# A change to a kernel

A Trainium2 kernel in raw Bass. Each change is traced through the code before it is run; then its result is given, and at the end why.

## The inputs

From the reference program:

~~~python
D_MODEL = 1024
BATCH = 1
SEQ = 512
DEPTH = 2
HEAD_DIM = 64
N_Q_HEADS = 12
N_KV_HEADS_A = 4
N_MEM_HEADS = 4
N_MEM = 256
MIX_WIDTH = (N_Q_HEADS + N_MEM_HEADS) * HEAD_DIM
W_IN_A = (N_Q_HEADS + 2 * N_KV_HEADS_A + N_MEM_HEADS) * HEAD_DIM
W_IN_B = (3 * N_Q_HEADS + N_MEM_HEADS) * HEAD_DIM
WINDOW = 128
BLOCK = 128
GRID_W = 64
NA_ROWS_MAX = 8
NA_COLS = 16
D_FF = -(-8 * D_MODEL // (3 * 256)) * 256
N_LAYERS_A = (DEPTH + 1) // 2
N_LAYERS_B = DEPTH // 2
EPS = 1e-6
NEG_INF = -1e30
N_META = 16
D_CONV = 512
CONV_A_WIDTH = 3
DN_HEADS = 4
DN_HEAD_DIM = 128
DN_DIM = DN_HEADS * DN_HEAD_DIM
DN_CONV_WIDTH = 4
DN_CHUNK = 64
D_MIX = D_CONV + DN_DIM
IN_DIM = 3 * D_CONV + 4 * DN_DIM + 2 * DN_HEADS
SWA_HEADS = 16
SWA_KV_HEADS = 4
SWA_HEAD_DIM = 64
SWA_WINDOW = 128
SWA_BLOCK = 128
D_FF_2 = 2816
FFN_CONV_WIDTH = 3
N_EVEN = (DEPTH + 1) // 2
N_ODD = DEPTH // 2
_drawn_inputs = setup_inputs
def setup_inputs(seed=0):
    out = dict(first_inputs(seed))
    for name, value in second_inputs(seed + 1).items():
        if name != "x":
            out[name + "_2"] = value
    return out
def setup_inputs(seed=0):
    import zlib
    import numpy as np
    out = dict(_drawn_inputs(seed))
    spreads = {}
    factors = {'norm_mix': 3.776,
     'norm_mem': 8.0,
     'sink_a': 78.351,
     'dn_norm_w_2': 3.446,
     'swa_q_norm_w_2': 8.0,
     'swa_k_norm_w_2': 8.0,
     'swa_sinks_2': 8.0}
    for name, (base, spread) in spreads.items():
        noise = np.random.default_rng([zlib.crc32(name.encode()), seed]).standard_normal(out[name].shape)
        drawn = base * np.exp(spread * noise) if base else spread * noise
        out[name] = __import__('jax').numpy.asarray(drawn.astype(out[name].dtype))
    for name, factor in factors.items():
        out[name] = (out[name] * factor).astype(out[name].dtype)
    return out
~~~

## The kernel

This version passes the check below. Parts that the changes do not touch are left out, as marked.

~~~python
import math
from contextlib import ExitStack, contextmanager
import concourse.bass as bass
from concourse import mybir
P = 128
D = 1024
DT = D // P
META = 16
SEQ = 512
TOK = META + SEQ
HALF = TOK // 2
MEM = 256
HD = 64
FF_T = 2816 // P
FF_G = 2
FF_J = FF_T // FF_G
UP, DOWN = DT, FF_J
EPS = 1e-6
NEG = -1e30
RING = 2
BANK = 512
KEY_STEP = P + META
N_NORM = 10
L0_PAIRS = [(0, 3), (1, 4), (2, 5), (6, 9), (7, 10), (8, 11)]
L3_PAIRS = [(0, 4), (1, 5), (2, 6), (3, 7), (8, 12), (9, 13), (10, 14), (11, 15)]
RPB_R, RPB_C, GRID = 15, 31, 64
# ... lines 27 to 32 stand in the diff
SILU_SET = "silu_and_others"
class Stage:
    def __init__(self, kind, slab0, pair0, tile0, tn0, ffn0, col0, val0, h, blk=None, pre=None, post=None, to=None,
                 nf=None, nv=None, nt=None, blocks=None, bias=None, sink=None, qt=None, kt=None, group=None, y=None,
                 layer=None, conv=None, y2=None, what=None, n=None):
        self.kind, self.blk, self.layer = kind, blk, layer
        self.slab0, self.pair0 = slab0, pair0
        self.tile0, self.tn0, self.ffn0, self.col0, self.val0 = tile0, tn0, ffn0, col0, val0
        self.h, self.to, self.pre, self.post = h, to, pre, post
# ... lines 42 to 51 left out
def plan():
# ... lines 53 to 75 left out
    def tail(gain, blk, layer, conv, following, mixed=False):
# ... lines 77 to 83 left out
        for _ in range(FF_G):
# ... lines 85 to 101 left out
        s_blocks.append(dict(q=META + P * b, nq=P, keys=[(KEY_STEP * (b - 1), P + KEY_STEP)],
                             chunks=[(0, P, b - 1), (KEY_STEP, P, b), (P, META, 4)], bias="band"))
# ... lines 104 to 120 left out
    tail(7, 2, 0, True, (8, 2))
    proj(4, 2, 2)
    out[-1].what = "qk"
# ... lines 124 to 126 left out
    out[-1].mixed = True
    slabs(MIXED, UP)
    c["tn"] += MIXED
    tail(9, 2, 1, True, None, True)
    out[-1].gate, out[-1].used = 3, 1
    return out, kinds
CHUNKS = [(0, META)] + [(META + P * b, P) for b in range(4)]
# ... lines 134 to 157 stand in the diff
    ALU, ACT, AX = mybir.AluOpType, mybir.ActivationFunctionType, mybir.AxisListType
    stages, kinds = plan()
    n_slabs = len(kinds)
    ctx = ExitStack()
    with ctx:
        def sb(name, shape, dt=f32):
            return ctx.enter_context(nc.sbuf_tensor(name, shape, dt))
# ... lines 165 to 171 left out
        ident, ones, halves, tri = (cst[:, i * P:(i + 1) * P] for i in range(4))
# ... lines 173 to 185 left out
        rows = sb("rows", [P, 12 + 16 + 8])
# ... lines 187 to 195 left out
        def region(name, words):
            at = nc.sbuf_base
# ... lines 198 to 210 left out
        small = region("small", 13664)
        h_at, wide_at = [0, WIDE], [2 * DT * TOK, 0]
        h_hi, h_lo, act_hi, act_lo, qk, val, y_sb = [], [], [], [], [], [], []
# ... lines 214 to 233 left out
        v_f = small("v_f", [P, 2, TOK])
        s_sb = small("s_sb", [P, 2, 2, 514], f32, 3584)
        p_t = small("p_t", [P, 2, 2, 4, P])
        n_max = small("n_max", [P, 2, 2])
        p_sum = small("p_sum", [P, 2, 2])
        p_inv = small("p_inv", [P, 2, 2])
        p_rec = small("p_rec", [P, 2, P])
        q_hi, q_lo = (small(n, [P, 2, TOK], f32r) for n in ("q_hi", "q_lo"))
        k_hi, k_lo = (small(n, [P, 2, 4 * KEY_STEP], f32r) for n in ("k_hi", "k_lo"))
        v_st = small("v_st", [P, 2, 5, P])
        sq = small("sq", [P, 2, TOK], f32, 7400)
        root = small("root", [P, 2, TOK])
        normed_o = small("normed_o", [P, 2, TOK])
        gated = small("gated", [P, TOK], f32, 4096)
        prod = small("prod", [P, TOK])
        padded = small("padded", [P, 2, 3 + TOK])
        rstd_sq = small("rstd_sq", [P, TOK], f32, 10600)
# ... lines 251 to 267 stand in the diff
        gate, beta = sb("gate", [P, 5, DN_H]), sb("beta", [P, 5, DN_H])
        dcol, dlast, ea = (sb(n, [P, DN_H]) for n in ("dcol", "dlast", "ea"))
        elasts = sb("elast", [P, 3, DN_H])
        w_ba = sb("w_ba", [P, DT, 8])
        w_ba_hi, w_ba_lo = sb("w_ba_hi", [P, DT, 8], f32r), sb("w_ba_lo", [P, DT, 8], f32r)
        ps = ctx.enter_context(nc.psum_tensor("ps", [P, 8 * BANK], f32))
# ... lines 274 to 287 left out
        def quad(k, n):
            return ps[:, k * BANK:k * BANK + DN_H * n].rearrange("p (h n) -> p h n", h=DN_H)
# ... lines 290 to 315 left out
        ba_done, ba_dve, ba_act, gate_made = sem("ba_done"), sem("ba_dve"), sem("ba_act"), sem("gate_made")
# ... lines 317 to 319 left out
        d_sem = {(part, engine): sem(f"{part}_{engine}") for part in ("pre", "levels", "tail")
                 for engine in ("pe", "dve", "act", "pool")}
        stored = sem("stored")
        N_FIRST, N_LOADS = 2, 6
        META_T, SEQ_T = slice(0, META), slice(META, TOK)
# ... lines 325 to 331 left out
            if n > 1:
                with loop(1, n) as i:
                    body(i)
        class Chunk:
            def __init__(self, c):
                self.c, (self.t0, self.n) = c, CHUNKS[c]
# ... lines 338 to 343 stand in the diff
            def after(self, engine, part, maker, name):
                engine.wait_ge(d_sem[part, maker], dn_at[part, maker, self.c, name])
        def rounds():
            for r in range(-1, len(CHUNKS) + 1):
                for i in range(PIECES):
                    mid = Chunk(r) if 0 <= r < len(CHUNKS) else None
                    here = mid if mid and i < len(mid.levels) else None
                    old = Chunk(r - 1) if r >= 1 else None
                    new = Chunk(r + 1) if r + 1 < len(CHUNKS) else None
                    yield here, mid, old, new, i
        class Pair:
            def __init__(self, st, g, pos):
# ... lines 356 to 359 left out
                self.nq, self.n = self.c["nq"], sum(n for _, n in self.c["keys"])
# ... lines 361 to 392 left out
        def _(sp):
# ... lines 394 to 400 left out
            sp.dma_start(rows[:, 0:12], d["sink_a"].partition_broadcast(P)).then_inc(loaded, 16)
            sp.dma_start(rows[:, 12:28], d["sink_b"].partition_broadcast(P)).then_inc(loaded, 16)
            sp.dma_start(rows[:, 28:36], d["dn_rows"].partition_broadcast(P)).then_inc(loaded, 16)
            sp.dma_start(w_ba[:, :, :], d["w_ba"].rearrange("(m p) t -> p m t", p=P)).then_inc(loaded, 16)
            def load_slabs(q, s, size, src, at):
                sp.wait_ge(lo_done, 2 * (2 * q + s - 1))
                sp.dma_start(raw[:, s, 0:size * P], src[at]).then_inc(raw_full[s], 16)
            at, seen = RING, {UP: RING, DOWN: 0}
            def stream(upto):
                nonlocal at
                upto = min(upto, n_slabs)
                while at < upto:
# ... lines 413 to 416 left out
                    src, first, q0 = d["slabs8" if size == UP else "slabs11"], seen[size], at // 2
# ... lines 418 to 421 left out
                    at = end
            def load_bias(st, i):
# ... lines 424 to 435 left out
                for h in range(2):
                    for r in range(2):
                        src = d["rpb"]
                        off = (2 * i + h) * (RPB_R * RPB_W) + (1 - r) * RPB_W
# ... lines 440 to 442 left out
            for n, st in enumerate(stages):
                if st.kind == "even":
                    stream(st.slab0)
                    sp.wait_ge(y_lo_ready, st.pair0)
                    sp.dma_start(dn_cst[:, :], d["dn_consts"]).then_inc(loaded, 16)
# ... lines 448 to 462 left out
        def _(pool):
            def split_lo(q, s, size, parts=(0, 1)):
                for n, (a, b) in enumerate(((0, size // 2), (size // 2, size))):
# ... lines 466 to 468 left out
                    nc.gpsimd.tensor_tensor(w_lo[:, s, a * P:b * P], raw[:, s, a * P:b * P],
                                            w_hi[:, s, a * P:b * P].bitcast(f32), ALU.subtract).then_inc(lo_done, 1)
            at = 0
            def streamed(upto):
                nonlocal at
                at = upto
            def stream(upto):
                nonlocal at
                upto = min(upto, n_slabs)
                while at < upto:
# ... lines 479 to 485 left out
                    at = end
            def prepare(st):
# ... lines 488 to 504 left out
                def stage_k(i):
                    if st.mixed:
                        read_before(i, s_done)
                        at = i // st.group + st.kt
# ... lines 509 to 606 left out
            def gated_split(st, m):
# ... lines 608 to 611 left out
                nc.gpsimd.tensor_tensor(h_lo[st.h][:, m, :], conv_y[:, m, :], h_hi[st.h][:, m, :].bitcast(f32),
                                        ALU.subtract).then_inc(gated_lo, 1)
            def head_split(st):
                for j in range(4):
                    pool.wait_ge(head_hi, j + 1)
                    nc.gpsimd.tensor_tensor(h_lo[st.h][:, 4 + j, :], normed_o[:, j % 2, :],
                                            h_hi[st.h][:, 4 + j, :].bitcast(f32), ALU.subtract).then_inc(head_lo, 1)
            def delta(st):
# ... lines 620 to 630 stand in the diff
                                past = Chunk(here.c - 1)
# ... lines 632 to 642 stand in the diff
                            old.after(pool, "tail", "pe", "o")
# ... lines 644 to 654 stand in the diff
            for n, st in enumerate(stages):
                if st.kind == "delta":
                    stream(st.slab0)
                    delta(st)
                if st.kind == "tn" and st.what == "head":
                    head_split(st)
# ... lines 661 to 668 left out
        def _(act):
            def split_hi(q, s, size=UP, parts=(0, 1)):
# ... lines 671 to 752 left out
            def attend(st):
                off = 1 if st.sink is None else 0
                def probs(p, h):
                    act.wait_ge(max_ready, 2 * p.count + h + 1)
# ... lines 757 to 762 left out
                def turned(p, h):
                    cs = p.c["chunks"]
                    full = sum(1 for ch in cs if ch[1] == P)
                    act.wait_ge(pt_done, 2 * p.count + h + 1)
                    if counted(p.count - 1):
                        act.wait_ge(pv_done, p.count - 1)
# ... lines 769 to 776 left out
                def turned_both(p):
                    act.wait_ge(pt_done, 2 * p.count + 2)
                    act.wait_ge(pv_done, p.count - 1)
# ... lines 780 to 783 left out
                    nc.scalar.activation(p_t[0:META, p.slot, :, p.full, 0:p.nq],
                                         bank(6 + p.slot)[0:META, 2 * P:4 * P].rearrange("p (h n) -> p h n", h=2)[:, :, 0:p.nq],
                                         ACT.Copy).then_inc(pt_ready[0], 1)
# ... lines 787 to 790 left out
                def hidden(p):
                    if p.b == 4 and p.tile < MIXED:
                        w = Hidden(st, p.tile)
                        act.wait_ge(acc_free[w.s], w.q + 1)
                        nc.scalar.activation(head_sq[:, w.s, :], qk[st.h][:, w.tile, :], ACT.Square).then_inc(tn_sq, 1)
# ... lines 796 to 804 left out
                def spread(p):
                    act.wait_ge(inv_ready, p.count + 1)
                    if counted(p.count - 1):
                        act.wait_ge(pv_done, p.count - 1)
                    nc.scalar.activation(p_rec[0:p.nq, p.slot, :].rearrange("p (h n) -> p h n", h=2),
                                         p_inv[0:p.nq, p.slot, :].unsqueeze(2).to_broadcast([p.nq, 2, HD]),
                                         ACT.Copy).then_inc(rec_ready, 1)
                def move_y(p):
                    act.wait_ge(pv_done, p.count + 1)
                    if counted(p.count - 1):
                        act.wait_ge(y_lo_ready, p.count - 1)
                    nc.scalar.activation(y_sb[st.h][:, p.slot, 0:p.nq], bank(6 + p.slot)[:, 0:p.nq], ACT.Copy)\
                        .then_inc(y_moved, 1)
                def y_hi(p):
                    act.wait_ge(y_ready, p.count + 1)
                    nc.scalar.activation(outputs(st)[0][:, st.y + p.tile, p.q], y_sb[st.h][:, p.slot, 0:p.nq],
                                         ACT.Copy).then_inc(y_hi_ready, 1)
# ... lines 822 to 885 left out
            def even(st):
# ... lines 887 to 906 left out
                nc.scalar.activation(dn_s[:, 1, :, :], ba[:, :, 0:DN_H], ACT.Exp, scale=-1.0).then_inc(ba_act, 1)
# ... lines 908 to 925 left out
            def heads_norm(st):
                _, _, scale = tn_segments(st)
# ... lines 928 to 946 left out
            def tile_norm(st):
                buf, segs, scale = tn_segments(st)
                done = st.tn0
                for start, n, _ in segs:
                    def body(i):
# ... lines 952 to 964 left out
                        for s in range(RING):
                            act.wait_ge(head_ready, 2 * i + s + 1)
                            nc.scalar.activation(h_hi[st.h][:, 4 + 2 * i + s, :], normed_o[:, s, :], ACT.Copy)\
                                .then_inc(head_hi, 1)
                    act.wait_ge(d_sem["tail", "act"], dn_at["tail", "act", len(CHUNKS) - 1, "o"])
                    peeled(act.Fori, n // 2, body)
                    done += n
            def delta():
                def spread_gate(k):
                    nc.scalar.activation(gb[0:k.n, :, :], gate[:, k.c, :][0:k.n].unsqueeze(2).to_broadcast([k.n, DN_H, P]),
# ... lines 975 to 981 stand in the diff
                        k.after(act, "tail", "pe", "vn")
                        nc.scalar.activation(v_new[0:k.n, :, :], quad(7, P)[0:k.n], ACT.Copy, scale=-1.0).then_inc(done, 1)
                    if i == 4:
                        k.after(act, "tail", "pe", "o")
                        nc.scalar.activation(qkv[:, 8:12, k.tok], quad(3, k.n), ACT.Copy).then_inc(done, 1)
                def pre(k, i):
                    n, done = k.n, d_sem["pre", "act"]
                    if i == 0:
                        k.after(act, "pre", "dve", "dlast")
                        nc.scalar.activation(k.erow[:, :, 0:n], quad(0, n), ACT.Exp).then_inc(done, 1)
                        nc.scalar.activation(k.elast[0:n, :], dlast[0:n, :], ACT.Exp).then_inc(done, 1)
                    if i == 1:
                        nc.scalar.activation(e_m[k.sq4], diff[k.sq4], ACT.Abs).then_inc(done, 1)
                        k.after(act, "pre", "act", "abs")
# ... lines 996 to 1005 stand in the diff
                spread_gate(Chunk(0))
                for here, _, old, new, i in rounds():
                    if here:
                        level(here, here.levels[i])
                    if old:
                        tail(old, i)
                    if new:
                        pre(new, i)
            for st in stages:
                if st.kind == "memkv":
                    memkv(st)
                elif st.kind == "proj":
                    first_pair(st)
                    if st.what == "qk":
# ... lines 1020 to 1035 left out
        def _(pe):
# ... lines 1037 to 1042 left out
            def slab(q, s, blk, hi, lo, nb=UP, made=None, at=0):
                begin(q, s)
                for k in range(nb):
                    if k == nb // 2:
                        second_half(q, s)
                    if made is not None:
                        pe.wait_ge(made, at + k + 1)
# ... lines 1050 to 1143 left out
            def attend(st):
                def scores(p):
                    if p.b == 0:
                        pe.wait_ge(qk_staged, p.tile + (st.tile0 + 1))
                    if counted(p.count - 1):
                        pe.wait_ge(max_ready if st.bias else p_ready, 2 * p.count - (1 if st.mixed else 2))
# ... lines 1150 to 1159 left out
                def turn(p):
                    for h in range(2):
                        u = 2 * p.count + h
                        pe.wait_ge(p_ready, u + 1)
                        if counted(p.count):
                            pe.wait_ge(pt_ready[h], p.count)
                        for j, (col, n, _) in enumerate(p.c["chunks"]):
                            last = nc.tensor.transpose(bank(4 + h)[0:n, j * P:j * P + p.nq],
                                                       s_sb[0:p.nq, p.slot, h, 1 + col:1 + col + n],
                                                       ident[0:p.nq, 0:p.nq])
                        last.then_inc(pt_done, 1)
                def turn_both(p):
                    pe.wait_ge(p_ready, 2 * p.count + 2)
                    pe.wait_ge(pt_ready[0], p.count)
                    pe.wait_ge(y_ready, p.count - 1)
# ... lines 1175 to 1207 left out
                def values(p):
# ... lines 1209 to 1211 left out
                    if counted(p.count - 1):
                        pe.wait_ge(y_ready, p.count - 1)
                    cs = p.c["chunks"]
                    for h in range(1 if st.mixed else 2):
                        pe.wait_ge(pt_ready[h], p.count + 1)
# ... lines 1217 to 1224 left out
                    pe.wait_ge(rec_ready, p.count + 1)
                    nc.tensor.transpose(out[:, P:P + p.nq],
                                        p_rec[0:p.nq, p.slot, :],
                                        ident[0:p.nq, 0:p.nq]).then_inc(pv_done, 1)
# ... lines 1229 to 1248 left out
            def ffn(st):
                hi, lo, a_hi, a_lo = h_hi[st.h], h_lo[st.h], act_hi[st.h], act_lo[st.h]
                for g in range(FF_G):
# ... lines 1252 to 1257 left out
                    for s in range(RING):
                        slab(q0 + FF_J, s, st.used, a_hi, a_lo, nb=DOWN, made=act_ready,
                             at=st.ffn0 * FF_T + g * FF_J)
# ... lines 1261 to 1284 left out
            def tile_norm(st):
                buf, segs, _ = tn_segments(st)
                done = st.tn0
                for _, n, _ in segs:
# ... lines 1289 to 1296 left out
            def delta(st):
                def heads(out, lhs, rhs):
                    for h in range(DN_H):
                        last = nc.tensor.matmul(out[:, h, :], lhs(h), rhs(h), start=True, stop=True)
                    return last
                def turn(out, src, n):
# ... lines 1303 to 1335 stand in the diff
                        for h in range(DN_H):
                            nc.tensor.matmul(quad(3, P)[0:n, h, :], k_era[:, h, 0:n], state[:, h, :],
                                             start=True, stop=False)
                            last = nc.tensor.matmul(quad(3, P)[0:n, h, :], qkv[:, 8 + h, k.tok], neg_ident[:, :],
                                                    start=False, stop=True)
                        last.then_inc(done, 1)
                    if i == 1:
                        turn(quad(2, P)[0:n], lambda h: qkv[:, 4 + h, k.tok], P).then_inc(done, 1)
# ... lines 1344 to 1350 stand in the diff
                            nc.tensor.matmul(quad(3, n)[:, h, :], state[:, h, :], q_era[:, h, 0:n], start=True, stop=False)
                            last = nc.tensor.matmul(quad(3, n)[:, h, :], v_new[0:n, h, :], k.qk_t[0:n, h, 0:n],
                                                    start=False, stop=True)
                        last.then_inc(done, 1)
                    if i == 4:
                        k.after(pe, "tail", "dve", "kd")
                        heads(quad(2, P), lambda h: k_dec[0:n, h, :], lambda h: v_new[0:n, h, :]).then_inc(done, 1)
                def pre(k, i):
# ... lines 1359 to 1364 stand in the diff
                    if i == 1:
                        k.after(pe, "pre", "dve", "dlast")
                        k.after(pe, "pre", "act", "erow")
                        heads(quad(0, n)[0:n], lambda h: qkv[:, 4 + h, k.tok], lambda h: qkv[:, 4 + h, k.tok])\
                            .then_inc(done, 1)
                    if i == 2:
                        heads(quad(1, n)[0:n], lambda h: qkv[:, 4 + h, k.tok], lambda h: qkv[:, h, k.tok])\
                            .then_inc(done, 1)
# ... lines 1373 to 1382 stand in the diff
                    if here:
                        first_product(here, here.levels[i])
                    if old:
                        tail(old, i)
                    if here:
                        second_products(here, here.levels[i])
                    if new:
                        pre(new, i)
# ... lines 1391 to 1413 left out
        def _(dve):
# ... lines 1415 to 1432 left out
            def tt(*a, **kw):
                settle()
                busy[0] = True
                return nc.vector.tensor_tensor(*a, **kw)
            def ts(*a, **kw):
                settle()
                busy[0] = True
                return nc.vector.tensor_scalar(*a, **kw)
# ... lines 1441 to 1456 left out
            def fill(*a, **kw):
                settle()
                busy[0] = True
                return nc.vector.memset(*a, **kw)
# ... lines 1461 to 1469 left out
            def rest_of_tile(nm, src, hi, lo, k):
# ... lines 1471 to 1478 left out
                stt(lo[:, k, SEQ_T], src[:, k, SEQ_T], gain_both[:, k:k + 1], hi[:, k, SEQ_T].bitcast(f32),
                    ALU.mult, ALU.subtract).then_inc(h_ready, 1)
            def add_square(nm, k):
# ... lines 1482 to 1484 left out
                tt(sums, sums, acc(2 + n % 2, blk), ALU.add).then_inc(sq_added, 1)
                if nm.dual:
                    wait(sq_ready, n + 2)
                    tt(sq_sum_f[:, META_T], sq_sum_f[:, META_T], bank(7)[:, 0:META], ALU.add)
                    tt(sq_sum_f[:, SEQ_T], sq_sum_f[:, SEQ_T], acc(3, 1), ALU.add).then_inc(sq_added, 1)
# ... lines 1490 to 1498 left out
            def memkv(st):
# ... lines 1500 to 1507 left out
                for k in range(DT):
# ... lines 1509 to 1512 left out
                    else:
                        if k == 2:
                            root_cols(st)
                        tt(mv[:, layer, :, s * P:(s + 1) * P], acc(s, 0).rearrange("p (b n) -> p b n", b=2),
                           rstd_col[:, 0:2].unsqueeze(2).to_broadcast([P, 2, P]), ALU.mult).then_inc(acc_free[s], 1)
# ... lines 1518 to 1540 left out
                    tile = HEAD_TILES[2 * i + s] if st.what == "qk" else 2 * i + s
# ... lines 1542 to 1576 left out
            def attend(st):
# ... lines 1578 to 1582 left out
                def scores(p):
# ... lines 1584 to 1587 left out
                    if st.bias is None:
                        wait(s_done, p.count + 1)
# ... lines 1590 to 1593 left out
                    if counted(2 * p.count - 2):
                        wait(pt_done, 2 * p.count - 2)
# ... lines 1596 to 1598 left out
                    wait(s_done, p.count + 1)
                    for h in range(2):
                        first = 3e38
                        if st.sink is not None:
                            first = neg_sinks[st.sink][0:p.nq, bass.ds(2 * p.tile + h, 1)]
# ... lines 1604 to 1606 left out
                def invert(p):
                    wait(p_ready, 2 * p.count + 2)
                    if counted(p.count - 1):
                        wait(rec_ready, p.count - 1)
                    recip(p_inv[0:p.nq, p.slot, :], p_sum[0:p.nq, p.slot, :]).then_inc(inv_ready, 1)
                def normalise(p):
                    wait(y_moved, p.count + 1)
                    y = y_sb[st.h][:, p.slot, 0:p.nq]
                    tt(y, y, bank(6 + p.slot)[:, P:P + p.nq], ALU.mult).then_inc(y_ready, 1)
                def step(p):
# ... lines 1617 to 1621 left out
                    if st.mixed and p.b == 3 and p.tile < MIXED:
                        w = Hidden(st, p.tile)
                        ended(w.q, w.s)
                        scaled(halves_of(qk[st.h][:, w.tile, :], 2), split_acc, st.pre).then_inc(acc_free[w.s], 1)
# ... lines 1626 to 1638 left out
            def residual(q0, blk, nm, to):
                def add(m, i, s):
                    ended(i + q0, s)
                    xm = halves_of(x[:, m, span(blk)], blk)
                    tt(xm, xm, acc(s, blk), ALU.add).then_inc(acc_free[s], 1)
# ... lines 1644 to 1653 left out
            def ffn(st):
# ... lines 1655 to 1659 left out
                for g in range(FF_G):
                    q0 = (st.slab0 + g * (2 * FF_J + DT)) // 2
                    def body(j):
# ... lines 1663 to 1682 left out
                        tt(halves_of(act_lo[st.h][:, j, t], st.used), prod_ps,
                           halves_of(act_hi[st.h][:, j, t].bitcast(f32), st.used), ALU.subtract).then_inc(act_ready, 1)
# ... lines 1685 to 1687 left out
            def taps(out, src, w, sem_, first):
                n = len(w)
                for j in range(n):
# ... lines 1691 to 1694 left out
                    else:
                        wait(sem_, first + j)
# ... lines 1697 to 1700 left out
            def even(st):
                q0 = st.slab0 // 2
                for s in range(RING):
                    fill(padded[:, s, 0:3], 0.0).then_inc(padded_zero, 1)
# ... lines 1705 to 1711 left out
                tt(rstd[:, :], rstd[:, :], rstd_f[:, :], ALU.mult).then_inc(f_mean, 1)
                wait(f_rstd, 1)
                tt(rstd[:, :], rstd[:, :], rstd_f[:, :], ALU.mult).then_inc(rstd_ready, 1)
# ... lines 1715 to 1732 left out
                fill(ba[:, :, :], 0.0).then_inc(ba_dve, 1)
# ... lines 1734 to 1758 left out
                stt(gate[:, :, :], dn_s[:, 3, :, :], -1.0, ea[:, :].unsqueeze(1).to_broadcast([P, 5, DN_H]),
                    ALU.mult, ALU.mult).then_inc(gate_made, 1)
                recip(beta[:, :, :], dn_s[:, 1, :, :])
                for j in range(4):
                    ended(q0 + 12 + j // 2, j % 2)
                    v = halves_of(conv_y[:, j, :], 2)
                    tt(v, v, acc(j % 2, 2), ALU.mult).then_inc(acc_free[j % 2], 1)
            def tile_norm(st):
                buf, segs, _ = tn_segments(st)
                done = st.tn0
                for start, n, gain in segs:
                    def body(i):
                        for s in range(RING):
# ... lines 1772 to 1782 left out
                            tt(normed_o[:, s, :], normed_o[:, s, :], zed[:, 2 * i + s, :],
# ... lines 1784 to 1790 left out
            def delta():
                def per_token(v, m):
                    return v.unsqueeze(2).to_broadcast([v.shape[0], DN_H, m])
                def all_heads(m, n):
                    return m[0:n, 0:n].unsqueeze(1).to_broadcast([n, DN_H, n])
                def after(k, part, maker, name):
                    settle()
                    k.after(dve, part, maker, name)
                def level(k, s):
# ... lines 1800 to 1808 stand in the diff
                        after(k, "tail", "pe", "vks")
                        tt(res[0:n, :, :], quad(3, P)[0:n], per_token(beta[:, k.c, :][0:n], P), ALU.mult)\
                            .then_inc(done, 1)
                    if i == 2:
                        after(k, "tail", "pe", "kt")
                        tt(k_dec[0:n, :, :], quad(2, P)[0:n], per_token(k.elast[0:n, :], P), ALU.mult).then_inc(done, 1)
                    if i == 4:
                        after(k, "tail", "pe", "o")
                        tt(state[:, :, :], state[:, :, :], per_token(k.erow[:, :, n - 1], P), ALU.mult).then_inc(done, 1)
                    if i == 5:
                        after(k, "tail", "pe", "s")
                        tt(state[:, :, :], state[:, :, :], quad(2, P), ALU.add).then_inc(done, 1)
                def pre(k, i):
                    n, done = k.n, d_sem["pre", "dve"]
                    if i == 0:
                        after(k, "pre", "pe", "dcol")
                        copy(dcol[0:n, :], bank(1)[0:n, 0:DN_H]).then_inc(done, 1)
                        tt(diff[k.sq4], quad(0, n)[0:n], per_token(dcol[0:n, :], n), ALU.subtract).then_inc(done, 1)
                        tt(dlast[0:n, :], quad(0, n)[0:n, :, n - 1], dcol[0:n, :], ALU.subtract).then_inc(done, 1)
                    if i == 2:
                        after(k, "pre", "pe", "kk")
# ... lines 1830 to 1835 stand in the diff
                        tt(k.qk_t[k.sq4], quad(1, n)[0:n], em_t[k.sq4], ALU.mult).then_inc(done, 1)
# ... lines 1837 to 1842 stand in the diff
                    if old:
                        tail(old, i)
                    if new:
                        pre(new, i)
            for n, st in enumerate(stages):
                if st.kind == "memkv":
# ... lines 1849 to 1859 left out
                elif st.kind == "tn":
                    tile_norm(st)
                elif st.kind == "delta":
                    delta()
def constants():
    import numpy as np
# ... lines 1866 to 1876 stand in the diff
    inside = (col[None, :] >= start[:, None]) & (col[None, :] < start[:, None] + 16)
    parts.append(zero(np.tile(inside, (2, 1))))
    prev, cur = zero(c > p), zero(c <= p)
    meta = np.zeros((P, META))
    parts += [prev, meta, cur, cur, meta, zero(np.arange(META)[None, :] <= p)]
    consts = np.concatenate([np.asarray(a, np.float32) for a in parts], axis=1)
    dist = np.abs(np.arange(P)[:, None] + P - np.arange(3 * P)[None, :])
    slopes = np.float32(2.0) ** (np.float32(-8.0) * np.arange(1, 13, dtype=np.float32) / np.float32(12))
    order = [h for pair in L0_PAIRS for h in pair]
    alibi = np.where(dist <= P, -slopes[order][:, None, None] * dist.astype(np.float32), np.float32(NEG))
    return consts, dn_consts, alibi.reshape(6, 2, P, 3 * P).astype(np.float32)
def kernel(x, mem, norm_mix, norm_ffn, norm_mem, norm_final, w_in_a, sink_a, w_in_b, rpb_b, w_mem_kv, w_out,
# ... lines 1889 to 1891 left out
    import numpy as np
# ... lines 1893 to 1903 left out
        both = np.stack([gate, val], 1).reshape(FF_G, 2 * FF_J, P, DT * P)
# ... lines 1905 to 1911 left out
    def tail(w_o, up, down):
        eight.append(slabs_of(w_o))
        both, dn = ffn_slabs(up, down)
# ... lines 1915 to 1924 left out
    pairs = np.stack([slabs_of(wm[:, :512]), slabs_of(wm[:, 1024:1536])], 1).reshape(8, P, DT * P)
# ... lines 1926 to 1930 left out
    consts, dn_consts, alibi = constants()
# ... lines 1932 to 1935 left out
    two = lambda w: np.concatenate([w, w])[:, None]
# ... lines 1937 to 1958 left out
~~~

## The check

Each version is built for the chip and then run in the instruction-level simulator with its race detector on. The run must end, and the outputs must be finite and agree with the reference within bounds. A version can fail by a data race, a semaphore race, a deadlock, NaN or inf, wrong values, a read of memory that it has not written, or a refusal by the build. The simulator fills memory that was never written with NaN and refuses most reads of bytes that still belong to an earlier tile.

## Change 1, to the kernel above

~~~diff
--- before.py
+++ after.py
@@ -27,6 +27,7 @@
 RPB_W = 2 * GRID - 1
 DN_H = 4
 LEVELS = 7
+SIDE = P // 2
 MIXED = 6
 HEAD_TILES = (8, 9, 0, 1)
 ROOT_SET = "natural_log_exp_and_others"
@@ -134,24 +135,28 @@
 def levels_of(c):
     return [s for s in range(1, LEVELS) if (1 << s) < CHUNKS[c][1]]
 def delta_steps():
-    pre = dict(pe=["rows", "dcol", "kk", "kq", "at", "xm"], dve=["dcol", "d", "dlast", "a1", "a", "qk"],
-               act=["gb", "erow", "elast", "abs", "e", "at", "xm"], pool=["em", "first", "xt"])
     tail = dict(pe=["vks", "kt", "vn", "o", "s"], dve=["res", "kd", "s1", "s"], act=["vn", "o"], pool=["ke", "qe"])
-    at = {}
-    for part, engines in (("pre", pre), ("tail", tail)):
-        for engine, names in engines.items():
-            for c in range(len(CHUNKS)):
-                for i, name in enumerate(names):
-                    at[part, engine, c, name] = c * len(names) + i + 1
-    seen = dict(pe=0, dve=0, act=0, pool=0)
-    for c in range(len(CHUNKS)):
+    at, seen = {}, {}
+    def count(part, engine, c, name):
+        seen[part, engine] = seen.get((part, engine), 0) + 1
+        at[part, engine, c, name] = seen[part, engine]
+    for c, (_, n) in enumerate(CHUNKS):
+        two = n > SIDE
+        pre = dict(pe=["rows", "dcol", "kk", "kq", "at"], dve=["dcol", "d", "dlast", "a1", "a"] + (["m0", "m", "qk"] if two else ["m", "qk"]),
+                   act=["gb", "erow", "elast", "abs", "e"] + (["at0", "at", "off"] if two else ["at"]),
+                   pool=["em", "xm", "first", "xt"])
+        for part, engines in (("pre", pre), ("tail", tail)):
+            for engine, names in engines.items():
+                for name in names:
+                    count(part, engine, c, name)
         for s in levels_of(c):
             last = s == levels_of(c)[-1]
+            joins = 1 << s == SIDE
             for engine, names in (("pe", ["z", "xz"] if last else ["z", "xx", "xz"]),
-                                  ("dve", ["xt"] if last else ["x", "xt"]), ("act", ["z"]), ("pool", ["am"])):
+                                  ("dve", ["xt"] if last else ["x", "xt"]),
+                                  ("act", ["z", "d0", "d"] if joins else ["z"]), ("pool", [] if joins else ["am"])):
                 for name in names:
-                    seen[engine] += 1
-                    at["levels", engine, c, (name, s)] = seen[engine]
+                    count("levels", engine, c, (name, s))
     return at
 def build(nc, d):
     f32, f32r = mybir.dt.float32, mybir.dt.float32r
@@ -251,17 +256,20 @@
         rstd_f = small("rstd_f", [P, TOK])
         sq_sum_f = small("sq_sum_f", [P, TOK])
         four = [P, DN_H, P]
-        gb, diff, e_m, em_t, a_m, z_m, k_dec, q_era, k_era, state = (
+        gb, diff, e_m, em_t, a_m, k_dec, q_era, k_era, state = (
             small(n, four, f32, 0 if n == "gb" else None)
-            for n in ("gb", "diff", "e_m", "em_t", "a_m", "z_m", "k_dec", "q_era", "k_era", "state"))
-        a_ts, x_ms, x_ts = ([small(f"{n}{e}", four) for e in range(2)] for n in ("a_t", "x_m", "x_t"))
+            for n in ("gb", "diff", "e_m", "em_t", "a_m", "k_dec", "q_era", "k_era", "state"))
+        sides = [P, DN_H, SIDE]
+        z_m = small("z_m", sides)
+        a_ts, a_offs, x_ms, x_ts = ([small(f"{n}{e}", sides) for e in range(2)] for n in ("a_t", "a_off", "x_m", "x_t"))
+        x_fulls = [small(f"x_full{e}", four) for e in range(2)]
         qk_ts, erows = ([small(f"{n}{e}", four) for e in range(3)] for n in ("qk_t", "erow"))
-        a_lv = small("a_lv", [P, 2, DN_H, P])
+        a_lv = small("a_lv", [P, 2, DN_H, SIDE])
         neg_ident = small("neg_ident", [P, P])
         dn_cst = small("dn_cst", [P, d["dn_consts"].shape[1]], f32, 12416)
         res, v_new = big("res", four, f32, wide_at[0] + 20 * TOK), big("v_new", four)
-        level_mask = [dn_cst[:, i * P:(i + 1) * P] for i in range(LEVELS + 1)]
-        first_level, first_level_t = level_mask[LEVELS - 1], level_mask[LEVELS]
+        level_mask = [dn_cst[:, i * SIDE:(i + 1) * SIDE] for i in range(LEVELS + 1)]
+        first_level, first_level_t, side_ident = level_mask[LEVELS - 2:]
         ba = sb("ba", [P, 5, 8])
         rpb_raw = sb("rpb_raw", [P, 2, RPB_R - 1, GRID])
         dn_s = sb("dn_s", [P, 4, 5, DN_H])
@@ -338,6 +346,11 @@
                 self.tok = slice(self.t0, self.t0 + self.n)
                 self.levels = levels_of(c)
                 self.a_t, self.x_m, self.x_t = a_ts[c % 2], x_ms[c % 2], x_ts[c % 2]
+                self.a_off, self.x_full = a_offs[c % 2], x_fulls[c % 2]
+                self.sides = [slice(0, SIDE), slice(SIDE, P)] if self.n > SIDE else [slice(0, self.n)]
+                self.w = min(self.n, SIDE)
+                self.inverse = self.x_full if self.n > SIDE else self.x_t
+                self.sq1 = (slice(0, self.n), slice(None), slice(0, self.w))
                 self.qk_t, self.erow = qk_ts[c % 3], erows[c % 3]
                 self.elast = elasts[:, c % 3, :]
                 self.sq4 = (slice(0, self.n), slice(None), slice(0, self.n))
@@ -620,11 +633,11 @@
                 pool.wait_ge(loaded, 16 * N_LOADS + 16)
                 def over_heads(out, a, b, op, part):
                     nc.gpsimd.tensor_tensor(out, a, b, op).then_inc(d_sem[part, "pool"], 1)
-                def all_heads(m, n):
-                    return m[0:n, 0:n].unsqueeze(1).to_broadcast([n, DN_H, n])
+                def all_heads(m, n, w):
+                    return m[0:n, 0:w].unsqueeze(1).to_broadcast([n, DN_H, w])
                 for here, mid, old, new, i in rounds():
                     if here:
-                        s, n = here.levels[i], here.n
+                        s, n, w = here.levels[i], here.n, here.w
                         if i == 0:
                             here.after(pool, "pre", "act", "at")
                             if here.c:
@@ -632,11 +645,12 @@
                                 past.after(pool, "levels", "pe", ("z", past.levels[-1]))
                         elif i >= 2:
                             here.after(pool, "levels", "pe", ("z", s - 2))
-                        over_heads(a_lv[0:n, s % 2, :, 0:n], here.a_t[here.sq4], all_heads(level_mask[s - 1], n),
-                                   ALU.mult, "levels")
+                        if 1 << s < SIDE:
+                            over_heads(a_lv[0:n, s % 2, :, 0:w], here.a_t[here.sq1],
+                                       all_heads(level_mask[s - 1], n, w), ALU.mult, "levels")
                     if new and i == 2:
                         new.after(pool, "pre", "act", "e")
-                        over_heads(em_t[new.sq4], e_m[new.sq4], all_heads(tri, new.n), ALU.mult, "pre")
+                        over_heads(em_t[new.sq4], e_m[new.sq4], all_heads(tri, new.n, new.n), ALU.mult, "pre")
                     if mid and i == 4:
                         k = mid
                         if old:
@@ -644,11 +658,15 @@
                         over_heads(k_era[:, :, 0:k.n], qkv[:, 4:8, k.tok], k.erow[:, :, 0:k.n], ALU.mult, "tail")
                         over_heads(q_era[:, :, 0:k.n], qkv[:, 0:4, k.tok], k.erow[:, :, 0:k.n], ALU.mult, "tail")
                     if new and i == 5:
-                        n = new.n
+                        n, w = new.n, new.w
+                        new.after(pool, "pre", "dve", "m")
+                        unit = all_heads(side_ident, n, w)
+                        over_heads(new.x_m[new.sq1], unit, new.x_m[new.sq1], ALU.subtract, "pre")
                         new.after(pool, "pre", "act", "at")
-                        over_heads(new.x_t[new.sq4], new.a_t[new.sq4], all_heads(first_level_t, n), ALU.mult, "pre")
+                        over_heads(new.x_t[new.sq1], new.a_t[new.sq1], all_heads(first_level_t, n, w),
+                                   ALU.mult, "pre")
                         new.after(pool, "pre", "pool", "first")
-                        over_heads(new.x_t[new.sq4], all_heads(ident, n), new.x_t[new.sq4], ALU.subtract, "pre")
+                        over_heads(new.x_t[new.sq1], unit, new.x_t[new.sq1], ALU.subtract, "pre")
                     if mid and mid.c and i == 3:
                         gated_split(st, mid.c - 1)
                 stream(st.slab0 + 2)
@@ -975,7 +993,13 @@
                                          ACT.Copy).then_inc(d_sem["pre", "act"], 1)
                 def level(k, s):
                     k.after(act, "levels", "pe", ("z", s))
-                    nc.scalar.activation(z_m[k.sq4], quad(4, k.n)[0:k.n], ACT.Copy).then_inc(d_sem["levels", "act"], 1)
+                    p = slice(0, k.n) if 1 << s < SIDE else slice(SIDE, P)
+                    nc.scalar.activation(z_m[p, :, 0:k.w], quad(4, k.w)[p], ACT.Copy).then_inc(d_sem["levels", "act"], 1)
+                    if 1 << s == SIDE:
+                        k.after(act, "levels", "dve", ("xt", s - 1))
+                        for p in k.sides:
+                            nc.scalar.activation(k.x_full[p, :, p], k.x_t[p, :, :], ACT.Copy)\
+                                .then_inc(d_sem["levels", "act"], 1)
                 def tail(k, i):
                     done = d_sem["tail", "act"]
                     if i == 2:
@@ -996,10 +1020,12 @@
                         nc.scalar.activation(e_m[k.sq4], e_m[k.sq4], ACT.Exp, scale=-1.0).then_inc(done, 1)
                     if i == 4:
                         k.after(act, "pre", "pe", "at")
-                        nc.scalar.activation(k.a_t[k.sq4], quad(0, n)[0:n], ACT.Copy).then_inc(done, 1)
+                        for p in k.sides:
+                            nc.scalar.activation(k.a_t[p, :, 0:k.w], quad(0, n)[p, :, p], ACT.Copy).then_inc(done, 1)
+                        if n > SIDE:
+                            nc.scalar.activation(k.a_off[0:SIDE, :, :], quad(0, n)[0:SIDE, :, SIDE:P], ACT.Copy)\
+                                .then_inc(done, 1)
                     if i == 5:
-                        k.after(act, "pre", "pe", "xm")
-                        nc.scalar.activation(k.x_m[k.sq4], quad(1, n)[0:n], ACT.Copy).then_inc(done, 1)
                         if k.c + 1 < len(CHUNKS):
                             spread_gate(Chunk(k.c + 1))
                 act.wait_ge(gate_made, 1)
@@ -1303,33 +1329,46 @@
                     for h in range(DN_H):
                         last = nc.tensor.transpose(out[:, h, :], src(h), ident[0:n, 0:n])
                     return last
+                def on_sides(k, out, lhs, rhs):
+                    for h in range(DN_H):
+                        for p in k.sides:
+                            last = nc.tensor.matmul(out[p, h, :], lhs[p, h, 0:k.w], rhs[p, h, 0:k.w],
+                                                    start=True, stop=True)
+                    return last.then_inc(d_sem["levels", "pe"], 1)
                 def first_product(k, s):
-                    n, first = k.n, s == k.levels[0]
+                    if 1 << s == SIDE:
+                        k.after(pe, "pre", "act", "off")
+                        k.after(pe, "levels", "dve", ("x", s - 1))
+                        heads(quad(4, SIDE)[SIDE:P], lambda h: k.a_off[0:SIDE, h, :], lambda h: k.x_m[0:SIDE, h, :])\
+                            .then_inc(d_sem["levels", "pe"], 1)
+                        return
                     k.after(pe, "levels", "pool", ("am", s))
-                    if first:
-                        k.after(pe, "pre", "act", "xm")
+                    if s == k.levels[0]:
+                        k.after(pe, "pre", "pool", "xm")
                         if k.c:
                             past = Chunk(k.c - 1)
                             past.after(pe, "levels", "dve", ("xt", past.levels[-1]))
                     else:
                         k.after(pe, "levels", "dve", ("x", s - 1))
-                    heads(quad(4, n)[0:n], lambda h: a_lv[0:n, s % 2, h, 0:n], lambda h: k.x_m[0:n, h, 0:n])\
-                        .then_inc(d_sem["levels", "pe"], 1)
+                    on_sides(k, quad(4, k.w), a_lv[:, s % 2, :, :], k.x_m)
                 def second_products(k, s):
-                    n = k.n
                     k.after(pe, "levels", "act", ("z", s))
-                    if s != k.levels[0]:
+                    if s == k.levels[0]:
+                        k.after(pe, "pre", "pool", "xt")
+                    else:
                         k.after(pe, "levels", "dve", ("xt", s - 1))
+                    if 1 << s == SIDE:
+                        heads(quad(6, SIDE)[0:SIDE], lambda h: z_m[SIDE:P, h, :], lambda h: k.x_t[SIDE:P, h, :])\
+                            .then_inc(d_sem["levels", "pe"], 1)
+                        return
                     if s != k.levels[-1]:
-                        heads(quad(5, n)[0:n], lambda h: k.x_t[0:n, h, 0:n], lambda h: z_m[0:n, h, 0:n])\
-                            .then_inc(d_sem["levels", "pe"], 1)
-                    heads(quad(6, n)[0:n], lambda h: z_m[0:n, h, 0:n], lambda h: k.x_t[0:n, h, 0:n])\
-                        .then_inc(d_sem["levels", "pe"], 1)
+                        on_sides(k, quad(5, k.w), k.x_t, z_m)
+                    on_sides(k, quad(6, k.w), z_m, k.x_t)
                 def tail(k, i):
                     n, done = k.n, d_sem["tail", "pe"]
                     if i == 0:
                         k.after(pe, "tail", "pool", "qe")
-                        pe.wait_ge(gate_made, 3)
+                        pe.wait_ge(gate_made, 5)
                         if k.c:
                             Chunk(k.c - 1).after(pe, "tail", "dve", "s")
                             Chunk(k.c - 1).after(pe, "tail", "act", "o")
@@ -1344,7 +1383,9 @@
                     if i == 2:
                         k.after(pe, "tail", "dve", "res")
                         k.after(pe, "levels", "dve", ("xt", k.levels[-1]))
-                        heads(quad(7, P)[0:n], lambda h: k.x_t[0:n, h, 0:n], lambda h: res[0:n, h, :]).then_inc(done, 1)
+                        if n > SIDE:
+                            k.after(pe, "levels", "act", ("d", k.levels[-1]))
+                        heads(quad(7, P)[0:n], lambda h: k.inverse[0:n, h, 0:n], lambda h: res[0:n, h, :]).then_inc(done, 1)
                     if i == 3:
                         k.after(pe, "tail", "act", "vn")
                         for h in range(DN_H):
@@ -1359,6 +1400,8 @@
                     n, done = k.n, d_sem["pre", "pe"]
                     if i == 0:
                         k.after(pe, "pre", "act", "gb")
+                        if k.c:
+                            Chunk(k.c - 1).after(pe, "pre", "dve", "qk")
                         heads(quad(0, n), lambda h: gb[0:n, h, :], lambda h: tri[0:n, 0:n]).then_inc(done, 1)
                         nc.tensor.matmul(bank(1)[0:n, 0:DN_H], tri[0:n, 0:n], gate[0:n, k.c, :], start=True, stop=True)\
                             .then_inc(done, 1)
@@ -1373,10 +1416,6 @@
                     if i == 3:
                         k.after(pe, "pre", "dve", "a")
                         turn(quad(0, n)[0:n], lambda h: a_m[0:n, h, 0:n], n).then_inc(done, 1)
-                    if i == 5:
-                        k.after(pe, "pre", "dve", "qk")
-                        k.after(pe, "pre", "pool", "xt")
-                        turn(quad(1, n)[0:n], lambda h: k.x_t[0:n, h, 0:n], n).then_inc(done, 1)
                 for s in range(RING):
                     pe.wait_ge(acc_free[s], st.slab0 // 2)
                 for here, _, old, new, i in rounds():
@@ -1800,9 +1839,12 @@
                     n, done = k.n, d_sem["levels", "dve"]
                     if s != k.levels[-1]:
                         after(k, "levels", "pe", ("xx", s))
-                        tt(k.x_m[k.sq4], k.x_m[k.sq4], quad(5, n)[0:n], ALU.subtract).then_inc(done, 1)
+                        tt(k.x_m[k.sq1], k.x_m[k.sq1], quad(5, k.w)[0:n], ALU.subtract).then_inc(done, 1)
                     after(k, "levels", "pe", ("xz", s))
-                    tt(k.x_t[k.sq4], k.x_t[k.sq4], quad(6, n)[0:n], ALU.subtract).then_inc(done, 1)
+                    if 1 << s == SIDE:
+                        ts(k.x_full[0:SIDE, :, SIDE:P], quad(6, SIDE)[0:SIDE], -1.0, None, ALU.mult).then_inc(done, 1)
+                    else:
+                        tt(k.x_t[k.sq1], k.x_t[k.sq1], quad(6, k.w)[0:n], ALU.subtract).then_inc(done, 1)
                 def tail(k, i):
                     n, done = k.n, d_sem["tail", "dve"]
                     if i == 0:
@@ -1830,6 +1872,9 @@
                         after(k, "pre", "act", "e")
                         tt(a_m[k.sq4], quad(0, n)[0:n], e_m[k.sq4], ALU.mult).then_inc(done, 1)
                         tt(a_m[k.sq4], a_m[k.sq4], per_token(beta[:, k.c, :][0:n], n), ALU.mult).then_inc(done, 1)
+                        for p in k.sides:
+                            pairs = first_level[p, 0:k.w].unsqueeze(1).to_broadcast([p.stop - p.start, DN_H, k.w])
+                            tt(k.x_m[p, :, 0:k.w], a_m[p, :, p], pairs, ALU.mult).then_inc(done, 1)
                     if i == 4:
                         after(k, "pre", "pe", "kq")
                         after(k, "pre", "pool", "em")
@@ -1837,6 +1882,8 @@
                 wait(loaded, 16 * N_LOADS + 16)
                 fill(state[:, :, :], 0.0).then_inc(gate_made, 1)
                 ts(neg_ident[:, :], ident, -1.0, None, ALU.mult).then_inc(gate_made, 1)
+                for e in range(2):
+                    fill(x_fulls[e][SIDE:P, :, 0:SIDE], 0.0).then_inc(gate_made, 1)
                 for here, _, old, new, i in rounds():
                     if here:
                         level(here, here.levels[i])
@@ -1866,11 +1913,12 @@
     p, c = np.arange(P)[:, None], np.arange(P)[None, :]
     zero = lambda ok: np.where(ok, 0.0, NEG)
     parts = []
-    for s in range(1, LEVELS):
+    for s in range(1, LEVELS - 1):
         parts.append((p >> (s + 1) == c >> (s + 1)) & ((p >> s) & 1 == 0) & ((c >> s) & 1 == 1))
     parts.append((p >> 1 == c >> 1) & (p % 2 == 1) & (c % 2 == 0))
     parts.append((p >> 1 == c >> 1) & (p % 2 == 0) & (c % 2 == 1))
-    dn_consts = np.concatenate([np.asarray(a, np.float32) for a in parts], axis=1)
+    parts.append(p == c)
+    dn_consts = np.concatenate([np.asarray(a[:, :SIDE] | a[:, SIDE:], np.float32) for a in parts], axis=1)
     parts = [p == c, np.ones((P, P)), p // HD == c // HD, p <= c]
     col = np.arange(GRID)
     start = np.clip(col - 8, 0, GRID - 16)
~~~

### Trace

1. Hunks in order.
 - `SIDE = P // 2` = 64.
 - `delta_steps`: counters are rebuilt by `count`. Pre lists lose PE and ACT "xm", gain DVE "m0"/"m", ACT "at0"/"off" and Pool "xm". The joining level s=6 gains ACT "d0","d" and loses Pool "am".
 - Allocations: z_m, a_t, x_m, x_t and a_lv shrink to 64 columns per head; a_off and x_full are new; masks are 64 wide.
 - `Chunk`: sides, w, inverse, sq1.
 - Pool: am skipped at s=6; x_m and x_t made at i=5.
 - ACT: z_m by side, x_full diagonal, a_t by side, a_off; the x_m copy is removed.
 - PE: `on_sides`, join products in banks 4 and 6, `gate_made` 5, a new wait on "qk", the "xm" turn removed.
 - DVE: x_m first level, join write into x_full, two fills.
 - `constants`: folded masks plus an identity.

2. Counts. Chunk 0 has n=16, levels 1,2,3, not two-sided. Chunks 1 to 4 have n=128, levels 1..6, and only s=6 joins (1<<6 = 64).
 - DVE pre for n=128: dcol, d, dlast, a1, a, then the `for p in k.sides` loop gives m0 and m, then qk at i=4: 8 increments for 8 names. Chunk 0: 7 and 7.
 - ACT pre: gb, erow, elast, abs, e, then at0, at, off: 8. Chunk 0 has one side and no off: 6. The next gb is issued at i=5, after off, so its count follows.
 - Pool pre: em at i=2; xm, first, xt at i=5: 4.
 - PE pre: rows, dcol, kk, kq, at: 5.
 - PE levels: z, xx, xz through one increment per `on_sides`; the join gives z and xz. ACT join: z, d0, d. Pool join: none. DVE join: only "xt". All agree.
 - `gate_made`: 1 from even, 2 and 3 from state and neg_ident, 5 after two x_full fills, matching `pe.wait_ge(gate_made, 5)`.

3. Space, in words. gb to state: nine of 512 = 4608; z_m to 4864; eight of 256 to 6912; x_fulls to 7936; qk_ts and erows to 11008; a_lv to 11520; neg_ident to 11648. dn_cst starts at 12416 and is 8*64 = 512 wide, ending at 12928 of 13664. No overlap, and it fits.

4. Masks. The parts are s=1..5 (five), two first levels and the identity: eight, equal to `LEVELS + 1`. `level_mask[LEVELS - 2:]` is indices 5, 6, 7, three names. Each pattern lies inside a 64 block (s=5 requires p>>6 == c>>6), so `a[:, :SIDE] | a[:, SIDE:]` loses nothing. The operands are boolean, so `|` is legal. Level s uses index s-1, at most 4.

5. Mathematics. x_m = I - mask∘A, made directly from a_m with first_level (odd row, even column); x_t uses A^T and the transposed mask. These are transposes of each other, as the removed turn gave. At the join, a_off = A^T[0:64, 64:128] = A21^T. The z product is a_off^T x_m[0:64] = A21 X11, on partitions 64:128. The second is z^T x_t[64:128] = (X22 A21 X11)^T on partitions 0:64, and `ts(..., -1.0, None, ALU.mult)` stores its negative in x_full[0:64, :, 64:128]. With the diagonals and the zero corner this is X^T, so the matmul with lhsT = inverse gives X res. Correct.

6. Are all x_full bytes written before "vn"? The corner [64:128, 0:64] comes from the fills, covered by the wait for 5 at tail i=0. The diagonals come from ACT, covered by `("d", k.levels[-1])`. The off block comes from DVE, covered by `("xt", k.levels[-1])`. Chunk 0 uses x_t, covered by xt of s=3. ACT's diagonal copy waits `("xt", s - 1)` = xt 5, the last x_t update. Closed.

7. Legality. lhsT and rhs share start partition 0 or 64; outputs start at 0 or 64. Could the (0,0) and (64,64) tiles collide in one bank? They write different quadrants, 0-1 and 2-3. The Trainium skill (PSUM) reports the collision of two row tiles for one bank × quadrant, while quoting AWS more broadly for one bank. `start=True` clears only the written quadrants. The join's (0,64) write in bank 4 follows `("x", s - 1)`, and DVE got there after xx 5 and ACT's z 5, so the earlier (64,64) write and its read are done. Bank 6 follows xt 5. Each quad at width 64 is 256 columns in one bank. DVE's a_m[64:128] and first_level[64:128] start in the same quadrant. Pool's new operands are all SBUF.

8. Removed waits. PE "xm" used to wait for DVE "qk" and Pool "xt", and ACT waited for PE "xm".
 - Bank 1: DVE's qk read against the next dcol write is closed by `Chunk(k.c - 1).after(pe, "pre", "dve", "qk")`. That qk is issued a round earlier, so there is no cycle.
 - e_m: may ACT's next abs overwrite it while Pool's em still reads? ACT waits for the new "dlast"; DVE reaches that after the old qk, which waited for Pool "em". Closed.
 - x_t first read: `k.after(pe, "pre", "pool", "xt")` is now in `second_products`. x_m first read: the wait on Pool "xm", itself behind DVE "m".
 - Bank 0: the next rows write waits for the next gb, issued by ACT after off. The PSUM page calls ScalarE's queue strict FIFO.

9. Reuse by parity, round r with new = r+1 (say r=2, chunk 3 reusing chunk 1).
 - x_m is written by DVE at i=2. Its last PE reader is z 6 of chunk 1, and DVE passed xz 6 of chunk 1 in round 1. Closed.
 - x_t is written by Pool at i=5 after ACT "at" of chunk 3. ACT issued that after its chunk 1 "d" copy. PE's join read of x_t precedes the chunk 2 z products that Pool waits for.
 - a_t: ACT passed chunk 1's z values, which follow Pool's am. a_off: z 6 was likewise passed.
 - x_full for chunk 3 is written at round 3, i=5. Its reader, chunk 1's vn, was in round 2, i=2, before the z 6 that ACT waits for and the xz 6 that DVE waits for.
 - z_m at s=6 is written after z 6, which PE issues behind xz 5. a_lv keeps its two slots with the s-2 waits; at i=0 the wait on the past z 6 covers the previous chunk.

10. Moved buffers against other stages.
 - state now starts at 4096, over gated; it previously covered 4608 to 5120, gated's tail and prod, so its fill already had to follow both.
 - x_full (6912 to 7936) meets sq at 7400. The normalisation lines before delta are partly left out; DVE's results there come from the PE sums over sq, so its later fill follows by data.
 - neg_ident at 11520 meets rstd_f, which DVE reads again after `wait(f_rstd, 1)`; its own later write follows through `settle()`.
 - After delta, ACT's norm waits for tail "o" of chunk 4, behind PE's reads of x_full0 and qk_t1. erow1 (9984 to 10496) is read last by DVE and overlaps normed_o, whose printed writer is DVE, which calls `settle()` before each instruction.

11. Weighing. No count, formula or ordering fault was found. The riskiest new access is PE's vn read of x_full, with four blocks from two engines; `k.after(pe, "levels", "act", ("d", k.levels[-1]))` together with the xt wait and gate_made 5 closes it. What remains is the partly unseen reuse of sq and rstd_f. The forecast is a pass.

Verdict before the run: it passes the check (chance of passing: 85 in 100).

### Result

The version passed the check. It also gave the right result on a Trainium2 chip.

## Why change 1 passed

A near version failed with a data race:

~~~text
RaceCondition: Serialization hazard (Pool instruction with Q7 core 4 reading SBUF partitions 64-79 then Pool instruction with Q7 core 0 reading SBUF partitions 64-79): the earlier instruction is Pool instruction #589 and engine Pool is only synchronized with Pool instructions through #586 when the current instruction issues; two Q7 cores both reading, or both writing, the same 16 SBUF partitions at the same time can corrupt data and hang the Pool engine (seen on trn2 hardware). Make the Pool engine wait for the earlier instruction's completion before it issues the current one.
Earlier instruction:
[cut]
~~~

From that version to this one (the hunks that bear on the fault; 4 others are left out):

~~~diff
--- before.py
+++ after.py
@@ -647,13 +648,8 @@
                         if 1 << s < SIDE:
                             over_heads(a_lv[0:n, s % 2, :, 0:w], here.a_t[here.sq1],
-                                       all_heads(level_mask[s - 1], slice(0, n), w), ALU.mult, "levels")
-                        else:
-                            here.after(pool, "levels", "dve", ("xt", s - 1))
-                            for p in here.sides:
-                                nc.gpsimd.tensor_copy(here.x_full[p, :, p], here.x_t[p, :, :])\
-                                    .then_inc(d_sem["levels", "pool"], 1)
+                                       all_heads(level_mask[s - 1], n, w), ALU.mult, "levels")
                     if new and i == 2:
                         new.after(pool, "pre", "act", "e")
-                        over_heads(em_t[new.sq4], e_m[new.sq4], all_heads(tri, slice(0, new.n), new.n), ALU.mult, "pre")
+                        over_heads(em_t[new.sq4], e_m[new.sq4], all_heads(tri, new.n, new.n), ALU.mult, "pre")
                     if mid and i == 4:
                         k = mid
@@ -664,12 +660,9 @@
                     if new and i == 5:
                         n, w = new.n, new.w
-                        new.after(pool, "pre", "dve", "a")
-                        for p in new.sides:
-                            over_heads(new.x_m[p, :, 0:w], a_m[p, :, p], all_heads(first_level, p, w), ALU.mult, "pre")
-                        new.after(pool, "pre", "pool", "m")
-                        unit = all_heads(side_ident, slice(0, n), w)
+                        new.after(pool, "pre", "dve", "m")
+                        unit = all_heads(side_ident, n, w)
                         over_heads(new.x_m[new.sq1], unit, new.x_m[new.sq1], ALU.subtract, "pre")
                         new.after(pool, "pre", "act", "at")
-                        over_heads(new.x_t[new.sq1], new.a_t[new.sq1], all_heads(first_level_t, slice(0, n), w),
+                        over_heads(new.x_t[new.sq1], new.a_t[new.sq1], all_heads(first_level_t, n, w),
                                    ALU.mult, "pre")
                         new.after(pool, "pre", "pool", "first")
@@ -1003,4 +996,9 @@
                     p = slice(0, k.n) if 1 << s < SIDE else slice(SIDE, P)
                     nc.scalar.activation(z_m[p, :, 0:k.w], quad(4, k.w)[p], ACT.Copy).then_inc(d_sem["levels", "act"], 1)
+                    if 1 << s == SIDE:
+                        k.after(act, "levels", "dve", ("xt", s - 1))
+                        for p in k.sides:
+                            nc.scalar.activation(k.x_full[p, :, p], k.x_t[p, :, :], ACT.Copy)\
+                                .then_inc(d_sem["levels", "act"], 1)
                 def tail(k, i):
                     done = d_sem["tail", "act"]
@@ -1875,4 +1873,7 @@
                         tt(a_m[k.sq4], quad(0, n)[0:n], e_m[k.sq4], ALU.mult).then_inc(done, 1)
                         tt(a_m[k.sq4], a_m[k.sq4], per_token(beta[:, k.c, :][0:n], n), ALU.mult).then_inc(done, 1)
+                        for p in k.sides:
+                            pairs = first_level[p, 0:k.w].unsqueeze(1).to_broadcast([p.stop - p.start, DN_H, k.w])
+                            tt(k.x_m[p, :, 0:k.w], a_m[p, :, p], pairs, ALU.mult).then_inc(done, 1)
                     if i == 4:
                         after(k, "pre", "pe", "kq")
~~~

It holds because every printed Pool compute instruction in `delta` starts at partition 0. Core 4 therefore always serves partitions 64-79 there, and no other core does. The new side-by-side blocks could most easily have broken this, since `self.sides` includes `slice(SIDE, P)`.

These lines keep it right. `all_heads(m, n, w)` slices `m[0:n, 0:w]`. `self.sq1` begins with `slice(0, self.n)`. The per-side work sits elsewhere: DVE writes `tt(k.x_m[p, :, 0:k.w], a_m[p, :, p], pairs, ALU.mult)` and ACT writes `k.x_full[p, :, p]`. Pool then waits for `"m"` and works on all partitions at once.

The near version ran both per-side loops on Pool. Its second pass started at 64, so core 0 read 64-79 while core 4 of an earlier start-0 instruction could still be reading them. Pool was synchronised only through #586, not #589. The likely pair is a `k_era` or `q_era` product of chunk 0 at i=4 and the second-side `x_m` product of chunk 1 at i=5; the message does not name the operands. The `x_full` `tensor_copy` loop had the same form.

The deciding rule, that two cores must not both read the same 16 partitions unordered, comes from the message. The Trainium skill's GPSIMD page supplies that consecutive Pool instructions are no barrier between cores.

The trace in hindsight. The counts in step 2, the word offsets in steps 3 and 10 and the masks in step 4 recompute as stated. Steps 5, 6 and 9 carry the forecast: the algebra, the writes of the four blocks of `x_full` by two engines and the reuse by parity.

The trace missed the risk that broke the near version. Step 7 checked Pool's new operands only for being in SBUF and did not look at their start partitions, so its pass reasons are incomplete, though the passing code has no such fault. Step 10 rested partly on left-out normalisation lines. The run found no race there in the simulator. The chip's right result supports step 7's use of the (0,0) and (64,64) tiles in one bank, without proving it for every timing.

To carry over. When Pool work is split by partition halves, check each operand's start partition against the preceding Pool instructions: a start of 64 puts core 0 on partitions that core 4 serves from start 0, and where both read or both write them, that needs a wait or an explicit drain that shows the earlier instruction complete.
